# A change to a kernel

A Trainium2 kernel in Tile. Each change is traced through the code before it is run; then its result is given, and at the end why.

## The inputs

From the reference program:

~~~python
D_MODEL = 1024
BATCH = 1
SEQ = 1024
DEPTH = 1
DN_HEADS = 8
DN_HEAD_DIM = 128
DN_W = DN_HEADS * DN_HEAD_DIM
DN_CONV = 4
DN_CHUNK = 64
NSA_HEADS = 16
NSA_GROUPS = 4
NSA_REP = NSA_HEADS // NSA_GROUPS
NSA_HEAD_DIM = 64
NSA_W = NSA_HEADS * NSA_HEAD_DIM
NSA_KV_W = NSA_GROUPS * NSA_HEAD_DIM
CMP_LEN = 32
CMP_STRIDE = 16
CMP_HIDDEN = 2 * NSA_HEAD_DIM
SLC_LEN = 64
SLC_TOPK = 8
WINDOW = 256
ATT_QBLK = 128
SLC_QBLK = 64
D_FF = 4 * D_MODEL
IN_WIDTH = 4 * DN_W + 2 * DN_HEADS + NSA_W + 6 * NSA_KV_W + 3 * NSA_HEADS + 2 * D_MODEL
EPS = 1e-6
NEG = -1e30
FORCE = 1e9
kernel_name = "hybrid_gdn_nsa_parallel_block"
_drawn_inputs = setup_inputs
def setup_inputs(seed: int = 0) -> dict:
    key = jax.random.key(seed)
    ks = jax.random.split(key, 24)
    f32 = jnp.float32
    L = DEPTH
    def nrm(k, shape, scale):
        return jax.random.normal(k, shape, f32) * scale
    def gain(k, n):
        return 1.0 + 0.02 * jax.random.normal(k, (L, n), f32)
    dt = jnp.exp(jax.random.uniform(ks[4], (L, DN_HEADS), f32, math.log(1e-3), math.log(1e-1)))
    flat = CMP_LEN * NSA_HEAD_DIM
    return {
        "x": nrm(ks[0], (BATCH, SEQ, D_MODEL), 1.0),
        "norm_mix": gain(ks[1], D_MODEL),
        "w_in": nrm(ks[2], (L, D_MODEL, IN_WIDTH), D_MODEL ** -0.5),
        "dn_conv": nrm(ks[3], (L, DN_CONV, 3 * DN_W), DN_CONV ** -0.5),
        "dn_a_log": jnp.log(jax.random.uniform(ks[5], (L, DN_HEADS), f32, 1.0, 16.0)),
        "dn_dt_bias": dt + jnp.log(-jnp.expm1(-dt)),
        "dn_out_norm": gain(ks[6], DN_HEAD_DIM),
        "nsa_q_norm": gain(ks[7], NSA_HEAD_DIM),
        "nsa_k_norm_cmp": gain(ks[8], NSA_HEAD_DIM),
        "nsa_k_norm_slc": gain(ks[9], NSA_HEAD_DIM),
        "nsa_k_norm_win": gain(ks[10], NSA_HEAD_DIM),
        "cmp_pos_k": nrm(ks[11], (L, CMP_LEN, NSA_HEAD_DIM), 0.1),
        "cmp_w1_k": nrm(ks[12], (L, flat, CMP_HIDDEN), flat ** -0.5),
        "cmp_w2_k": nrm(ks[13], (L, CMP_HIDDEN, NSA_HEAD_DIM), CMP_HIDDEN ** -0.5),
        "cmp_pos_v": nrm(ks[14], (L, CMP_LEN, NSA_HEAD_DIM), 0.1),
        "cmp_w1_v": nrm(ks[15], (L, flat, CMP_HIDDEN), flat ** -0.5),
        "cmp_w2_v": nrm(ks[16], (L, CMP_HIDDEN, NSA_HEAD_DIM), CMP_HIDDEN ** -0.5),
        "w_proj_dn": nrm(ks[17], (L, DN_W, D_MODEL), DN_W ** -0.5),
        "w_proj_nsa": nrm(ks[18], (L, NSA_W, D_MODEL), NSA_W ** -0.5),
        "w_out": nrm(ks[19], (L, D_MODEL, D_MODEL), D_MODEL ** -0.5),
        "norm_mlp": gain(ks[20], D_MODEL),
        "w_up": nrm(ks[21], (L, D_MODEL, D_FF), D_MODEL ** -0.5),
        "w_down": nrm(ks[22], (L, D_FF, D_MODEL), D_FF ** -0.5),
    }
def setup_inputs(seed=0):
    import zlib
    import numpy as np
    out = dict(_drawn_inputs(seed))
    spreads = {}
    factors = {'norm_mix': 4.202,
     'dn_out_norm': 8.0,
     'nsa_q_norm': 8.0,
     'nsa_k_norm_cmp': 107.304,
     'nsa_k_norm_slc': 24.492,
     'nsa_k_norm_win': 25.612,
     'cmp_pos_k': 8.0,
     'cmp_pos_v': 26.704,
     'norm_mlp': 12.792}
    for name, (base, spread) in spreads.items():
        noise = np.random.default_rng([zlib.crc32(name.encode()), seed]).standard_normal(out[name].shape)
        drawn = base * np.exp(spread * noise) if base else spread * noise
        out[name] = __import__('jax').numpy.asarray(drawn.astype(out[name].dtype))
    for name, factor in factors.items():
        out[name] = (out[name] * factor).astype(out[name].dtype)
    return out
~~~

## The kernel

This version passes the check below. Parts that the changes do not touch are left out, as marked.

~~~python
from contextlib import ExitStack
from types import SimpleNamespace
import numpy as np
import concourse.bass as bass
import concourse.tile as tile
from concourse import mybir
from concourse._compat import with_exitstack
F32 = mybir.dt.float32
F32R = mybir.dt.float32r
BF16 = mybir.dt.bfloat16
AF = mybir.ActivationFunctionType
OP = mybir.AluOpType
AX = mybir.AxisListType
PSUM = bass.MemoryType.PSUM
DRAM = bass.MemoryType.DRAM
S = 1024
D = 1024
NT = 8
NDN = 8
NG = 4
NCMP = 63
DFF = 4096
EPS = 1e-6
BIG = 1e35
FLT_MIN = 1.17549435e-38
ASTR = 128 * 128 + 128
# ... lines 27 to 33 stand in the diff
    f = np.float32
    p = np.arange(128)[:, None]
    c = np.arange(128)[None, :]
    same = (p // CH) == (c // CH)
    ident = (p == c).astype(f)
    tri = (same & (p <= c)).astype(f)
    blk = same.astype(f)
    i, j = p % CH, np.arange(CH)[None, :]
    m1 = np.where(j < i, 0, 1e30).astype(f)
    m2 = np.where(i <= j, 0, -1e30).astype(f)
    l1 = ((i // 32 == j // 32) & (i // 16 != j // 16)).astype(f)
    l2 = (i // 32 != j // 32).astype(f) + 0 * m1
    d = p + 896 - np.arange(1024)[None, :]
    msel = np.where(d >= 0, 0, BIG).astype(f)
    d = p + 256 - np.arange(384)[None, :]
    mwin = np.where((d >= 0) & (d < 256), 0, BIG).astype(f)
# ... lines 50 to 58 stand in the diff
    hot = ((((p >= 80) & (p < 92)) | ((p >= 96) & (p < 112))) & (p % 4 == r)).astype(f)
    anyv = (pos[:, :, 0] >= 31).astype(f)
    j = np.arange(16)[None, None, :]
    bt = pos // 64
    forced = (j == 0) | (j == bt)
    okm = ((j <= bt) & ~forced).astype(f).reshape(128, 128)
    addm = np.where(forced, 1e9, np.where(j <= bt, 0.0, -1e30)).astype(f).reshape(128, 128)
    def far(pos):
        v = np.stack([-f(slope(h)) * (pos - 512).astype(f) for h in range(16)]).reshape(4, 4, -1)
        out = []
        for _ in range(3):
            hi = (v.view(np.uint32) & np.uint32(0xFFFFF000)).view(f)
            out.append(hi)
            v = v - hi
        return np.concatenate(out, 1)
    kx = np.zeros((4, 2, 64, 1024), f)
    kx[:, 0, 0:16] = np.where(np.arange(1024)[None] // 64 == np.arange(16)[:, None], 1e30, 0)
    kx[:, :, 16:28] = far(np.arange(1024))[:, None]
    kx[:, 0, 49:64:2] = kx[:, 0, 1:16:2]
    kx[:, 1, 48:64] = kx[:, 0, 0:16]
    for br in range(2):
        for hl in range(2):
            kx[:, br, 32 + 8 * hl + 4 * br:36 + 8 * hl + 4 * br] = -1.0
    kcc = np.zeros((4, 32, 256), f)
# ... lines 83 to 89 stand in the diff
        for k in names:
            at[k] = (i, o, parts[k].shape[1])
            o += parts[k].shape[1]
        packs.append(np.ascontiguousarray(np.concatenate([parts[k] for k in names], axis=1)))
    return packs, at, kx, kcc
def prep(I):
    f = np.float32
    I = {k: np.asarray(v, dtype=f) for k, v in I.items()}
    con = np.ascontiguousarray
    def units(w, n):
        k, c = w.shape
# ... lines 101 to 103 left out
    gt = w[:, 6720:8768]
    sm = np.concatenate([w[:, 4096:4112], w[:, 6672:6720]], 1)
    nb = np.concatenate([w[:, 5648:5904], w[:, 6160:6416], w[:, 5904:6160], w[:, 6416:6672], w[:, 4112:5136]], 1)
    nb = nb.reshape(4, 2, 128, 8, 256).transpose(3, 0, 2, 1, 4)
    pn = I["w_proj_nsa"][0].reshape(4, 2, 2, 64, 1024).transpose(0, 2, 1, 3, 4).reshape(1024, 1024)
    conv = I["dn_conv"][0].T.reshape(24, 128, 4).transpose(1, 0, 2).reshape(128, 96)
    twice = [np.concatenate([I[n][0], I[n][0]])[:, None] for n in ("nsa_q_norm", "nsa_k_norm_slc", "nsa_k_norm_win")]
    cst, _, kx, kcc = constants()
    cols = np.concatenate([I["norm_mix"][0].reshape(8, 128).T, I["norm_mlp"][0].reshape(8, 128).T,
                           I["dn_out_norm"][0][:, None]] + twice + [conv], 1)
    rows = np.concatenate([I["dn_a_log"][0], I["dn_dt_bias"][0], I["nsa_k_norm_cmp"][0]])[None]
    cw1, cpos = [], []
    for n in ("k", "v"):
        cw1.append(I["cmp_w1_" + n][0].reshape(4, 4, 128, 128).transpose(0, 2, 1, 3))
        cpos.append(I["cmp_pos_" + n][0].reshape(16, 128).T)
# ... lines 119 to 121 left out
    return dict(
        x=con(I["x"][0].T.reshape(8, 128, 1024)), w_dn=units(dn, 32), w_gt=units(gt, 16), w_sm=units(sm, 1)[0], w_cp=units(w[:, 5136:5648], 4), w_nb=con(nb),
        w_pd=units(I["w_proj_dn"][0], 8), w_pn=units(pn, 8), w_o=units(I["w_out"][0], 8), w_u=units(I["w_up"][0], 32),
        w_d=con(wd), cols=con(cols), rows=con(rows), cw1=con(cw1), cpos=con(cpos), cw2=con(cw2),
        cst0=cst[0], cst1=cst[1], cst2=cst[2], kx=kx, kcc=kcc)
@with_exitstack
def body(ctx: ExitStack, tc: tile.TileContext, A, out):
    nc = tc.nc
    V, SC, GP, PE, SY = nc.vector, nc.scalar, nc.gpsimd, nc.tensor, nc.sync
    _, AT, _, _ = constants()
    PL, stacks = SimpleNamespace(), {}
    def pool(n, bufs=1, side="left", **kw):
        stacks[n] = ExitStack()
        setattr(PL, n, stacks[n].enter_context(tc.tile_pool(name=n, bufs=bufs, side=side, **kw)))
    def bank(n, bufs):
        pool(n, bufs, space=PSUM)
    def shut(*names):
        for n in names:
            stacks.pop(n).close()
    cp = ctx.enter_context(tc.tile_pool(name="consts", bufs=1))
    wp = ctx.enter_context(tc.tile_pool(name="wp", bufs=1))
    pool("cq")
    dr = ctx.enter_context(tc.tile_pool(name="scratch", bufs=1, space=DRAM))
    def f(ap):
        return ap.bitcast(F32) if ap.dtype == F32R else ap
    def act(o, i, fn=AF.Copy, **kw):
        return SC.activation(o, i, fn, **kw)
    def mm(o, l, r, start, stop):
        return PE.matmul(o, l, r, start=start, stop=stop, skip_group_check=True)
    def dup(ap, n):
        p = ap.shape[0]
        return ap.rearrange("p (n d) -> p n d", n=n).unsqueeze(2).to_broadcast([p, n, 2, 64])
    def split(src, hi, lo):
        act(hi, src)
        V.tensor_tensor(lo, src, f(hi), OP.subtract)
    def gemm(ps, ks):
        n = len(ks)
        for i, (lh, ll, rh, rl) in enumerate(ks):
            mm(ps, lh, rh, i == 0, False)
            mm(ps, lh, rl, False, False)
            mm(ps, ll, rh, False, i == n - 1)
# ... lines 163 to 171 stand in the diff
    bank("ga", 1)
    bank("gb", 1)
    for n in "tsc":
        bank("p" + n, 2)
    ctx.enter_context(tc.tile_pool(name="pad", bufs=1, side="right")).tile([128, 8], F32, name="pad")
    pool("hp", side="right")
    pool("pb", side="right")
    pool("pa")
    xs = []
    sm_raw = PL.pa.tile([128, 8, 64], F32, name="smr")
    SY.dma_start(sm_raw, A["w_sm"])
    cols = cp.tile([128, A["cols"].shape[1]], F32, name="cols")
    SY.dma_start(cols, A["cols"])
    for half in range(2):
        for k in range(8):
            xs.append(PL.pa.tile([128, 512], F32, name=f"x{half}{k}"))
            SY.dma_start(xs[-1], A["x"][k, :, half * 512:(half + 1) * 512])
        if half == 0:
            load_consts(cp, 0)
            cp_raw = [wp.tile([128, 4, 128], F32, name="wr", bufs=3) for _ in range(2)]
            for i in range(2):
                SY.dma_start(cp_raw[i], A["w_cp"][0][:, 4 * i:4 * i + 4])
    ident = K("ident")
    rows = cp.tile([128, A["rows"].shape[1]], F32, name="rows")
    SY.dma_start(rows, A["rows"][0].partition_broadcast(128))
    mhalf = cp.tile([128, 64], F32, name="mhalf")
    GP.memset(mhalf, -0.5)
    def rsqrt(o, ss, scale, eps):
        n = ss.shape[1]
        V.tensor_scalar(o, ss, scale, eps, op0=OP.mult, op1=OP.add)
        GP.tensor_tensor(o, o, mhalf[:ss.shape[0], :n], OP.pow)
    def root_rows(sa, ps, tag, sb, r4, rd=None):
        p = ps.tile([128, 512], F32, name=tag)
        for i in range(4):
            mm(p[:, i:i + 1], sa[:, i * 128:(i + 1) * 128], K("ones")[:, 0:1], True, True)
# ... lines 207 to 209 left out
        V.tensor_tensor(d, ident.unsqueeze(1).to_broadcast([128, 4, 128]),
                        r4.unsqueeze(2).to_broadcast([128, 4, 128]), OP.mult)
        p = ps.tile([128, 512], F32, name=tag)
        mm(p, K("ones"), flat(d), True, True)
        return p
    gcd = dr.tile([8, 1024], F32, name="gcd")
    ond = dr.tile([8, 128, 1024], F32, name="ond")
# ... lines 217 to 223 left out
    asc = [dr.tile([NT, ASTR], F32, name=f"asc{i}") for i in range(2)]
    xzs = [dr.tile([2, NT, ASTR], F32, name=f"xzs{i}") for i in range(2)]
# ... lines 226 to 238 left out
    hh = PL.hp.tile([128, 8, S], F32R, name="hh")
    hl = PL.hp.tile([128, 8, S], F32R, name="hl")
    def proj(ps, ks, half):
        sl = slice(half * 512, (half + 1) * 512)
        gemm(ps, [(ks[k][0], ks[k][1], hh[:, k, sl], hl[:, k, sl]) for k in range(8)])
    HALF = [slice(0, 512), slice(512, 1024)]
    turn_g = [0]
    def gtile(w=512):
        turn_g[0] += 1
        if turn_g[0] % 2:
            return PL.gb.tile([128, w], F32, name="g") if hasattr(PL, "gb") else PL.pT.tile([128, w], F32, name="T")
        return PL.ga.tile([128, w], F32, name="g")
    def flat(ap):
        return ap.rearrange("p a b -> p (a b)")
    due = []
    def at(step, rank, fn, *args):
        due.append((step, rank, len(due), fn, args))
    sm = parts(sm_raw[:, 0:4], 64) + parts(sm_raw[:, 4:8], 64)
    rows_r = PL.hp.tile([128, 2, 512], F32, name="rr")
    col_r = PL.hp.tile([128, 64], F32, name="cr")[:, 0:8]
    def x_part(half, k):
        x = xs[8 * half + k]
        sl = HALF[half]
        act(hh[:, k, sl], x, AF.Copy, scale=cols[:, k:k + 1])
        V.scalar_tensor_tensor(hl[:, k, sl], x, cols[:, k:k + 1], f(hh[:, k, sl]), op0=OP.mult, op1=OP.subtract)
    def x_sums(half):
        sa = [PL.pa.tile([128, 512], F32, name=f"sa{i}") for i in range(2)]
        for k in range(8):
# ... lines 267 to 271 left out
            (GP if half or k >= 4 else V).tensor_tensor(sa[k // 4], sa[k // 4], sq, OP.add)
# ... lines 273 to 281 left out
    def cp_out(u, half, ps):
        x = CX["x", u]
        for q, o in ((slice(0, 64), 0), (slice(64, 128), S - 64)):
            dst = x[q, o:o + S].rearrange("p (l b) -> p b l", b=64)[:, 32 * half:32 * half + 32]
            V.tensor_tensor(dst, by_block(ps[q]), by_block(rows_r[q, half]), OP.mult)
        if half:
            SY.dma_start(x[64:128, 0:S - 64], x[0:64, 64:S])
            SY.dma_start(x[0:64, S:2 * S], x[64:128, S - 64:2 * S - 64])
    CX = {}
    exT = PL.pb.tile([64, S], F32, name="exT")
    CX["x", 0] = PL.pb.tile([128, 2 * S], F32, name="cx")
# ... lines 293 to 295 left out
    proj(p_sm, sm, 0)
# ... lines 297 to 300 left out
    proj(p_cp, CX["w", 0], 0)
    x_root(0, sa)
    small_out(0, p_sm)
    cp_out(0, 0, p_cp)
    sa = x_sums(1)
    p_sm, p_cp = [PL.pc.tile([128, 512], F32, name="c") for _ in range(2)]
    proj(p_sm[0:64], sm, 1)
    proj(p_cp, CX["w", 0], 1)
    x_root(1, sa)
# ... lines 310 to 316 stand in the diff
    ek = PL.cq.tile([128, 8, NT], F32, name="ek")
    beta = PL.cq.tile([128, 8, NT], F32, name="beta")
    hbeta = PL.cq.tile([128, 8, NT], F32, name="hbeta")
    beg = PL.cq.tile([128, 8, NT], F32, name="beg")
    def gating():
        pb = PL.pb
        ext = PL.pt.tile([128, NT, 64], F32, name="tp")
        for t in range(NT):
            PE.transpose(ext[:, t, :], exT[:, t * 128:(t + 1) * 128], ident[:64, :64])
        act(gates, ext[:, :, 16:64], AF.Tanh, scale=0.5)
# ... lines 327 to 343 stand in the diff
        V.tensor_scalar(hbeta, th, 0.25, 0.25, op0=OP.mult, op1=OP.add)
        xa = pb.tile([128, 8, NT], F32, name="xa")
        V.tensor_tensor(xa, ext[:, :, 8:16].rearrange("p t h -> p h t"),
                        rows[:, 8:16].unsqueeze(2).to_broadcast([128, 8, NT]), OP.add)
        e = pb.tile([128, 8, NT], F32, name="e")
        V.scalar_tensor_tensor(e, xa, -1.0, xa, op0=OP.mult, op1=OP.max)
        act(e, e, AF.Exp, scale=-1.0)
        na = pb.tile([128, 8], F32, name="na")
        act(na, rows[:, 0:8], AF.Exp)
        V.tensor_scalar(na, na, -1.0, None, op0=OP.mult)
        s1 = pb.tile([128, 8, NT], F32, name="s1")
        V.tensor_scalar(s1, e, 2.0, None, op0=OP.add)
        V.reciprocal(s1, s1)
        V.tensor_tensor(s1, s1, e, OP.mult)
        s2 = pb.tile([128, 8, NT], F32, name="th")
        V.tensor_tensor(s2, s1, s1, OP.mult)
        ln = pb.tile([128, 8, NT], F32, name="ln")
# ... lines 361 to 363 left out
        V.scalar_tensor_tensor(ln, ln, 1.0, s1, op0=OP.add, op1=OP.mult)
        V.tensor_scalar(ln, ln, 2.0, None, op0=OP.mult)
        V.scalar_tensor_tensor(ln, xa, 0.0, ln, op0=OP.max, op1=OP.add)
        V.tensor_tensor(ln, ln, na.unsqueeze(2).to_broadcast([128, 8, NT]), OP.mult)
        pg = PL.pc.tile([128, 64], F32, name="c")
        mm(pg, K("tri"), ln.rearrange("p h t -> p (h t)"), True, True)
        act(gc, pg.rearrange("p (h t) -> p h t", t=NT))
        pg = PL.pc.tile([128, 64], F32, name="c")
        mm(pg, K("blk"), ln.rearrange("p h t -> p (h t)"), True, True)
        V.tensor_tensor(ek, pg.rearrange("p (h t) -> p h t", t=NT), gc, OP.subtract)
        act(ek, ek, AF.Exp)
        act(eg, gc, AF.Exp)
        V.tensor_tensor(beg, beta, eg, OP.mult)
        pg = PL.pc.tile([64, 128], F32, name="c")
        PE.transpose(pg, gc.rearrange("p h t -> p (h t)"), ident)
        gct = pb.tile([64, 128], F32, name="gct")
        act(gct, pg)
        SY.dma_start(gcd.rearrange("h (t k) -> (h t) k", k=128), gct)
    kcb = PL.cq.tile([128, NG, 128], F32, name="kcb")
    vcb = PL.cq.tile([128, NG, 128], F32, name="vcb")
    def cp_prep(u):
        CX["w", u] = unit(A["w_cp"][u])
    def cp_rows(u, half):
        if half == 0:
            CX["x", u] = PL.pb.tile([128, 2 * S], F32, name="cx")
        ps = gtile()
        proj(ps, CX["w", u], half)
        cp_out(u, half, ps)
    def cmp_load(v):
        pos = PL.pb.tile([128, 16], F32, name="pos", bufs=2)
        SY.dma_start(pos, A["cpos"][v])
        CX["pos", v] = pos
        CX["w2", v] = PL.pb.tile([128, 64], F32, name="w2", bufs=2)
        SY.dma_start(CX["w2", v], A["cw2"][v])
    def cmp_hidden(u, i):
# ... lines 399 to 401 left out
        SY.dma_start(w1, A["cw1"][v, i])
        if i == 0:
            CX["h", u] = PL.ps.tile([128, 2, NCMP], F32, name="s")
        for j in range(4):
            l = 8 * i + 2 * j
            o = 64 * (l % 16) + l // 16
            mm(CX["h", u], w1[:, j, :], x.rearrange("p (g c) -> p g c", g=2)[:, :, o:o + NCMP],
               i == 0 and j == 0, i == 3 and j == 3)
        if u % 2 == 0:
            if i == 0:
                CX["pb", v] = PL.pb.tile([128, 4, 128], F32, name="pb")
            p = CX["pb", v]
            t_ = PL.pb.tile([128, 4, 128], F32, name="pt")
            V.tensor_tensor(t_ if i else p, w1,
                            CX["pos", v][:, 4 * i:4 * i + 4].unsqueeze(2).to_broadcast([128, 4, 128]), OP.mult)
            if i:
                V.tensor_tensor(p, p, t_, OP.add)
    def cmp_act(u):
        pb = PL.pb
        bp = PL.pc.tile([128, 1], F32, name="c")
        for j in range(4):
            mm(bp, CX["pb", u][:, j, :], K("ones")[:, 0:1], j == 0, j == 3)
        bias = pb.tile([128, 1], F32, name="bias", bufs=2)
        V.tensor_copy(bias, bp)
        a = pb.tile([128, 2, 2, NCMP], F32, name="ga", bufs=1)
        for i in range(2):
            act(a[:, i], CX["h", 2 * u + i], AF.Identity, bias=bias)
        b = pb.tile([128, 2, 2, NCMP], F32, name="gb", bufs=1)
# ... lines 430 to 433 left out
        act(b, b, AF.Tanh, scale=float(np.float32(np.sqrt(2 / np.pi))))
# ... lines 435 to 437 left out
    def cmp_out(u):
        pb = PL.pb
        pc = PL.pc.tile([128, 4, 64], F32, name="c")
        for o in (0, 64) if u else (0,):
            for g in range(NG):
                mm(pc[o:o + NCMP, g, :], CX["b", u][:, g // 2, g % 2, :], CX["w2", u], True, True)
        if u == 1:
            GP.memset(vcb, 0.0)
            for o in (0, 64):
                act(vcb[o:o + NCMP, :, o:o + 64], pc[o:o + NCMP], AF.Copy, scale=0.5)
            return
        kr = pb.tile([64, 4, 64], F32, name="ga")
        act(kr[:NCMP], pc[:NCMP], AF.Copy, scale=0.5)
        sq = pb.tile([64, 4, 64], F32, name="gb")
        V.tensor_tensor(sq[:NCMP], kr[:NCMP], kr[:NCMP], OP.mult)
        ss = pb.tile([64, 4], F32, name="kss")
        V.tensor_reduce(ss[:NCMP], sq[:NCMP], axis=AX.X, op=OP.add)
# ... lines 455 to 503 left out
    def t4(name, bufs, n=128):
        return pd.tile([128, 4, n], F32, name=name, bufs=bufs)
    def t2(name, bufs):
        return PL.p2.tile([128, 4, 128], F32, name=name, bufs=bufs)
# ... lines 508 to 510 left out
    Q2 = [slice(0, 64), slice(64, 128)]
# ... lines 512 to 547 left out
    def head(h, s0):
        H = {}
# ... lines 550 to 577 left out
        def k_natural(half):
            sl = S4[half]
# ... lines 580 to 588 left out
        def k_turn(half):
            sl = S4[half]
# ... lines 591 to 623 left out
        def blocks():
# ... lines 625 to 627 left out
            X = xi[:, 0]
# ... lines 629 to 708 left out
        def chunk(c):
# ... lines 710 to 722 left out
            if c < 15:
                p2 = PL.pc.tile([128, 128], F32, name="c")
                mm(p2, H["ke", half][:, i, :], vn, True, True)
                H["S"] = Sn = PL.p2.tile([128, 128], F32, name="St", bufs=2)
# ... lines 727 to 741 left out
        def out_turn(half):
# ... lines 743 to 748 left out
            SY.dma_start(odd[h, :, half * 512:(half + 1) * 512], flat(of))
        at(s0 - 2, 2, decay_rows)
        for i, s in enumerate((1, 0, 2, 3)):
# ... lines 752 to 777 left out
    def fill_rows(src, dst):
# ... lines 779 to 781 left out
        def go(half):
# ... lines 783 to 786 left out
            act(x, x, AF.Tanh, scale=0.5)
            SY.dma_start(dst[:, half * 512:(half + 1) * 512], x)
        return prep, [lambda s, i=i: at(s, 1, go, i) for i in range(2)]
    def fill_nb(u):
        w, X = [], {}
        def prep():
            for kp in range(4):
                wr = wp.tile([128, 2, 256], F32, name="wr", bufs=3)
                SY.dma_start(wr, A["w_nb"][u, kp])
# ... lines 796 to 798 left out
                w.append((wh, wl))
        def go(t):
            tk = slice(t * 128, (t + 1) * 128)
# ... lines 802 to 805 left out
            act(x, ps, AF.Copy, scale=col_r[:, t:t + 1])
# ... lines 807 to 809 left out
            sq = flat(t4("tmp", 1))[:, 0:256]
            act(sq, x, AF.Square)
            ss = PL.p2.tile([128, 4], F32, name="fss", bufs=2)
            V.tensor_reduce(ss, sq.rearrange("p (a b) -> p a b", a=4), axis=AX.X, op=OP.add)
            rsqrt(ss, ss, 1.0 / 64, EPS)
            x4 = x.rearrange("p (a b) -> p a b", a=4)
            V.tensor_tensor(x4, x4, ss.unsqueeze(2).to_broadcast([128, 4, 64]), OP.mult)
            X[t] = x
        def turn(t):
            tk = slice(t * 128, (t + 1) * 128)
            x = X.pop(t)
            pt = PL.pt.tile([128, 2, 128], F32, name="tp")
            for i in range(2):
                PE.transpose(pt[:, i, :], x[:, i * 128:(i + 1) * 128], ident)
            o = PL.p2.tile([128, 2, 128], F32, name="fo", bufs=2)
            if u < 2:
                act(o, pt, AF.Copy, scale=cols[:, 18 + u:19 + u])
            else:
                act(o, pt, AF.Copy, scale=qcol)
# ... lines 829 to 837 left out
    gts = [fill_rows(A["w_gt"][u], gtd[u]) for u in range(16)]
    s = 10
    for h in range(NDN):
        head(h, s)
        last = s
        s += 8
        fills = gts if h == 7 else nbs[6:] if h == 6 else [nbs[h], gts.pop(0)]
# ... lines 845 to 848 left out
                s += 1
    END, FULL = last + 24, last + 28
    def tail_b():
        shut("pb")
        pool("pf", side="right")
        pool("p2", side="right")
        for i in range(2):
            vns.append(PL.p2.tile([128, 128], F32, name=f"vn{i}", bufs=1))
            GP.memset(vns[i], 0.0)
    def tail_c():
        shut("pc", "ps", "pt", "gb", "pd", "p2")
        del PL.gb
        for n, b in (("S", 2), ("T", 2), ("m", 2), ("o", 1)):
            bank("p" + n, b)
        pool("pn")
    def tail_d():
        shut("pf", "hp")
        pool("pr", side="right")
# ... lines 867 to 887 stand in the diff
        V.tensor_copy(far, raw)
        QC = [[pn.tile([128, 4, 128], F32R, name=f"qc{i}{j}") for j in range(4)] for i in range(2)]
        for t in range(8):
            a = QC[t // 4][t % 4]
            V.tensor_copy(a[64:96], hot[64:96])
            V.tensor_copy(a[96:128].rearrange("p r (h c) -> p r h c", h=2), K("edge")[96:128, 2 * t:2 * t + 2]
                          .unsqueeze(1).unsqueeze(3).to_broadcast([32, 4, 2, 64]))
        nsp = [pn.tile([128, 80], F32, name=f"nsp{i}") for i in range(2)]
        for a in nsp:
            GP.memset(a, 0.0)
# ... lines 898 to 909 stand in the diff
        ks, kd, _ = kk[g]
        sl = slice(c * 512, (c + 1) * 512)
        src = nsd[4 + g // 2:8:2, 64 * (g % 2):64 * (g % 2) + 64, sl].rearrange("b p t -> p b t")
        ra, rb = [PL.pn.tile([128, 2, 512], F32, name=n) for n in ("ra", "rb")]
        SY.dma_start(ra[0:64], src)
        SY.dma_start(ra[64:128], A["kx"][g, :, :, sl].rearrange("b p t -> p b t"))
        SY.dma_start(rb[0:64], src)
        SY.dma_start(rb[64:128], src)
        act(ks[:, :, sl], ra)
        act(kd[:, :, sl], rb)
# ... lines 920 to 926 stand in the diff
        src = nsd[8 + 2 * g:10 + 2 * g, :, t * 128:(t + 1) * 128].rearrange("a (r d) t -> d (a r) t", r=2)
        SY.dma_start(raw[0:64], src)
        SY.dma_start(raw[64:128], src)
        return raw
    def g2(ap):
        return ap.rearrange("p a b -> p (a b)")
    def at3(when, fn, *args):
        if when < 0:
# ... lines 935 to 940 stand in the diff
        gt = gates[:, t, 12 * g:12 * g + 12].rearrange("p (r c) -> p r c", c=3)
        spans = []
        for br in range(2):
            t0 = 0 if br == 0 else max(0, t - 2)
            spans.append((t0, t + 1 - t0))
        def load():
            if t == 0:
                keys(g)
            X["qr"] = queries(g, t)
            X["qn"] = qn = PL.pn.tile([128, 2, 128], F32, name="qn", bufs=2)
            SY.dma_start(qn, nsd[8 + 2 * g:10 + 2 * g, :, t * 128:(t + 1) * 128].rearrange("a p t -> p a t"))
        def parts():
            qr = X["qr"]
            X["qd"] = qd = PL.pn.tile([128, 4, 128], F32R, name="qd", bufs=5)
            act(qd, qr)
            act(qc()[0:64], qr[0:64])
            V.tensor_tensor(qd[64:128], qr[64:128], f(qd[64:128]), OP.subtract)
# ... lines 958 to 981 stand in the diff
                V.scalar_tensor_tensor(pp, pc, FLT_MIN, pc, op0=OP.is_ge, op1=OP.mult)
                V.tensor_tensor(pp, pp, rc.unsqueeze(2).to_broadcast([128, 4, 64]), OP.mult)
                V.scalar_tensor_tensor(pp, pp, FLT_MIN, pp, op0=OP.is_ge, op1=OP.mult)
                pr = PL.pn.tile([128, 16, 4], F32, name="pr", bufs=2)
                V.tensor_reduce(pr.rearrange("p a b -> p (a b)"), pp.rearrange("p r c -> p c r"), axis=AX.X, op=OP.add)
                im = PL.pn.tile([128, 16], F32, name="im", bufs=2)
                V.tensor_reduce(im, pr[:, :, 0:3], axis=AX.X, op=OP.add)
                V.scalar_tensor_tensor(im, pr[:, :, 3], 0.5, im, op0=OP.mult, op1=OP.add)
                V.scalar_tensor_tensor(im[:, 1:16], pr[:, 0:15, 3], 0.5, im[:, 1:16], op0=OP.mult, op1=OP.add)
                V.tensor_tensor(im, im, okm[:, t, :], OP.mult)
                V.tensor_tensor(im, im, addm[:, t, :], OP.add)
                m8 = PL.pn.tile([128, 8], F32, name="m8", bufs=2)
                V.max(m8, im)
                V.match_replace(im, m8, im, -3e38)
# ... lines 996 to 1010 stand in the diff
        def cmp_part():
            p = X["pT"]
            X["pT"] = pT = PL.pn.tile([128, 2, 128], F32, name="PT", bufs=2)
# ... lines 1014 to 1027 stand in the diff
            if "mx" not in X:
                X["mx"] = PL.pn.tile([128, 2, 4], F32, name="mx", bufs=2)
                if t >= 4:
                    X["mx2"] = PL.pn.tile([128, 4], F32, name="mx2", bufs=2)
            ps = PL.pS.tile([128, 512], F32, name="S")
            mm(ps[:, :w], qc()[0:96, r, :], kk[g][0][0:96, br, t0 * 128 + a:t0 * 128 + b], True, True)
            mask = msel[:, 128 * (7 - t):] if br == 0 else mwin[:, 128 * (3 - n):]
            junk = PL.pn.tile([128, 512], F32, name="junk", bufs=2)
            o = X["mx2"][:, r:r + 1] if a else X["mx"][:, br, r:r + 1]
            V.tensor_tensor_reduce(junk[:, :w], ps[:, :w], mask[:, a:b], 1.0, 3e38, OP.add, OP.min, o)
        def peaks():
            mx = X["mx"]
            if t >= 4:
                V.tensor_tensor(mx[:, 0], mx[:, 0], X["mx2"], OP.min)
            mt = mts[i % 2]
# ... lines 1043 to 1049 stand in the diff
            for r in range(4):
                act(qc()[96:112, r, :], p[96:112], AF.Copy, scale=hot[96:112, r, 0:1])
        def weights(br, k):
            ks, kd, vv = kk[g]
            kt = slice(k * 128, (k + 1) * 128)
            ps = PL.pT.tile([128, 4, 128], F32, name="T")
            mm(g2(ps), kd[:, br, kt], g2(X["qd"]), True, False)
# ... lines 1057 to 1101 stand in the diff
            at3(i - 1.5, keys_half, g, 1)
        at3(i - 3.2, parts)
        at3(i - 2.75, cmp_scores)
        at3(i - 2.5, cmp_choose)
        at3(i - 2.2, cmp_turn)
        at3(i - 2.1, cmp_part)
        at3(i - 1.95, cmp_values)
        at3(i - 1.85, cmp_out)
        if t >= 4:
            at3(i - 1.7, choice)
            at3(i - 1.6, choice_rows)
        pk = []
        for br in range(2):
            n = spans[br][1]
            cut = [0, n] if n <= 4 else [0, (n + 1) // 2, n]
            pk += [(br, r, a * 128, b * 128) for a, b in zip(cut, cut[1:]) for r in range(4)]
        for j, args in enumerate(pk):
            at3(i - 1.47 + 1.0 * j / len(pk), peak, *args)
        at3(i - 0.42, peaks)
        at3(i - 0.3, peak_rows)
        at3(i - 0.2, peak_set)
        tiles = [(0, k) for k in [t] + list(range(t))]
        tiles += [(1, k) for k in [t, t - 2, t - 1] if k >= 0]
        n = len(tiles)
        lag = min(0.3, 2.5 / n)
        for j, (br, k) in enumerate(tiles):
# ... lines 1128 to 1139 stand in the diff
        for k in range(0, 8, 2):
            raw = PL.pn.tile([128, 2, 512], F32, name="ra" if k % 4 else "rb")
            SY.dma_start(raw, odd[k:k + 2, :, half * 512:half * 512 + 512].rearrange("a p t -> p a t"))
            split(raw, oh[:, k:k + 2], ol[:, k:k + 2])
    def dn_weights(half, c):
        D_["w", half, c] = unit(A["w_pd"][c])
    def dn_part(half, c, j):
        oh, ol = D_["o", half]
        ks = D_["w", half, c]
        if j == 0:
            D_["y"] = PL.ga.tile([128, 512], F32, name="g")
        for k in (2 * j, 2 * j + 1):
            mm(D_["y"], ks[k][0], oh[:, k], k == 0, False)
            mm(D_["y"], ks[k][0], ol[:, k], False, False)
            mm(D_["y"], ks[k][1], oh[:, k], False, k == 7)
    def dn_gate(half, c):
        sl = slice(half * 512, half * 512 + 512)
        th = PL.pr.tile([128, 512], F32, name="th", bufs=1)
        SY.dma_start(th, gtd[c, :, sl])
        V.scalar_tensor_tensor(th, th, 1.0, D_["y"], op0=OP.add, op1=OP.mult)
        SY.dma_start(mxd[c, :, sl], th)
    seq = [(g, t) for g in range(NG) for t in range(8)]
    for half in range(2):
        at3(0.2 + 16 * half, dn_rows, half)
        for c in range(8):
            e = 1.5 + 2 * (8 * half + c)
            if half and c >= 6:
                e = 22 + 2 * c
            at3(e - 0.5, dn_weights, half, c)
            for j in range(4):
                at3(e + j / 2, dn_part, half, c, j)
            at3(e + 1.8, dn_gate, half, c)
# ... lines 1172 to 1177 stand in the diff
    pool("pw", 4)
    pool("py", 4)
    shut("po", "pm", "pT", "pS", "ga", "pr")
    pool("pf", 4, side="right")
    bank("pq", 4)
    def big(right):
        return (PL.pf if right else PL.pe).tile([128, 8, 512], F32R, name="big")
    def t512(p, name, bufs=None):
        return p.tile([128, 512], F32, name=name, **({} if bufs is None else dict(bufs=bufs)))
    rows_o, mixes, ks = [], [], {}
    for half in range(2):
        rows_o.append([PL.py.tile([128, 8, 512], F32R, name="o") for _ in range(2)])
        mixes.append([big(True) for _ in range(2)])
    def ns_rows(half):
        for k in range(8):
            raw = t512(PL.pw, "a11")
            SY.dma_start(raw, ond[k, :, HALF[half]])
            split(raw, rows_o[half][0][:, k], rows_o[half][1][:, k])
    def ns_merge(c, half):
        if c not in ks:
            ks[c] = unit(A["w_pn"][c])
# ... lines 1199 to 1203 left out
        py = t512(PL.pq, "V")
        gemm(py, [(*ks[c][k], oh[:, k], ol[:, k]) for k in range(8)])
        V.scalar_tensor_tensor(th, th, 1.0, py, op0=OP.add, op1=OP.mult)
        GP.tensor_tensor(md, md, th, OP.add)
        act(mh[:, c], md, AF.Copy, scale=0.5)
# ... lines 1209 to 1219 left out
    def out_proj(half, c):
        mh, ml = mixes[half]
        if half == 0 or c >= CB:
            ks[c] = unit(A["w_o"][c])
        x = t512(PL.p5, "c", 8) if half else t512(PL.pw, "a12" if c < 4 else "a21")
        x1[half].append(x)
        SY.dma_start(x, A["x"][c, :, HALF[half]])
        ps = t512(PL.pq, "V")
# ... lines 1228 to 1233 left out
        else:
            sq = t512(PL.pw, "tmp", 2)
            act(sq, x, AF.Square)
            (V if half else GP).tensor_tensor(sums[half], sums[half], sq, OP.add)
    def root(half):
        return root_rows(sums[half], PL.pq, "Q", PL.pw, PL.p5.tile([128, 4], F32, name="r4", bufs=1), 2)
    def sub(o, a, b, eng=None):
        (eng or GP).tensor_tensor(o, a, b, OP.subtract)
    R = {}
# ... lines 1243 to 1245 left out
    def norm_first(r):
        R["raw"] = raw = f(big(False))
        R["B11"], R["B21"] = big(True), big(True)
        for k in range(8):
            V.scalar_tensor_tensor(raw[:, k], x1[0][k], cols[:, 8 + k:9 + k], r, op0=OP.mult, op1=OP.mult)
            parts_of("B21" if k >= 4 else "B11", raw[:, k], k % 4)
    def norm_second(r):
        raw = R["raw"]
        R["T2"], R["T3"] = big(True), big(True)
        b12, b22, t = [], [], []
        def head(j):
            b12.append(t512(PL.p5, "b", 4))
            V.scalar_tensor_tensor(b12[j], x1[1][j], cols[:, 8 + j:9 + j], r, op0=OP.mult, op1=OP.mult)
            sub(raw[:, j], b12[j], raw[:, j], V)
            b22.append(t512(PL.p5, "c", 8))
            V.scalar_tensor_tensor(b22[j], x1[1][4 + j], cols[:, 12 + j:13 + j], r, op0=OP.mult, op1=OP.mult)
        def second(j):
            t.append(t512(PL.p5, "c", 8))
            sub(t[j], b22[j], raw[:, j], V)
# ... lines 1265 to 1275 left out
        for j in range(4):
            sub(raw[:, 4 + j], raw[:, 4 + j], t[j])
            parts_of("T4", raw[:, 4 + j], j)
        yield
        for j in range(4):
            parts_of("T1", raw[:, j], j)
        R["B22"] = big(False)
        for j in range(4):
            parts_of("B22", b22[j], j, GP)
# ... lines 1285 to 1341 left out
    def up_mm(n, p):
# ... lines 1343 to 1350 left out
        for k in range(4):
            ck = slice(k * 128, (k + 1) * 128)
            first, last = k == 0 and p in (1, 2, 4, 5), k == 3
# ... lines 1354 to 1490 left out
def kernel(**inputs):
# ... lines 1492 to 1495 left out
    A, feed = {}, {}
    for n in _INS:
        feed[f"in_{n}_dram"] = arrays[n]
        A[n] = nc.dram_tensor(f"in_{n}_dram", arrays[n].shape, F32, kind="ExternalInput").ap()
# ... lines 1500 to 1504 left out
~~~

## The check

Each version is built for the chip and then run in the instruction-level simulator with its race detector on. The run must end, and the outputs must be finite and agree with the reference within bounds. A version can fail by a data race, a semaphore race, a deadlock, NaN or inf, wrong values, a read of memory that it has not written, or a refusal by the build. The simulator fills memory that was never written with NaN and refuses most reads of bytes that still belong to an earlier tile. Tile gives a tile its slot at its first write; tiles of one tag take their slots in the order in which the code first writes them, while other ready work may be reordered; a deadlock over slots is found when the kernel is built.

## Change 1, to the kernel above

~~~diff
--- before.py
+++ after.py
@@ -27,7 +27,7 @@
 CH = 64
 WB = 5
 CONST = (("ident", "tri", "blk", "ones", "anyv"), ("m1", "m2", "l1", "l2"),
-         ("msel", "mwin", "mcmp", "okm", "addm", "hot", "capd", "capw", "edge"))
+         ("msel", "mwin", "okm", "addm", "hot", "gsel", "edge", "mcmp"))
 def slope(h):
     return float(np.float32(2.0 ** (-8.0 * (h + 1) / 16)))
 def constants():
@@ -50,9 +50,7 @@
     pos = np.arange(8)[None, :, None] * 128 + p[:, :, None]
     cc = np.arange(64)[None, None, :]
     mcmp = np.where((pos >= cc * 16 + 31) & (cc < NCMP), 0, BIG).astype(f).reshape(128, 512)
-    c64 = np.arange(64)[None, :]
-    capd = np.where(p % 64 <= c64, 0, 1e30).astype(f)
-    capw = np.where(p % 64 > c64, 0, 1e30).astype(f)
+    gsel = ((p // 32 == np.arange(4)[None, :]) & (p % 32 < 3)).astype(f)
     th = np.arange(16)[None, :]
     edge = np.where(th % 2, p - 112 == 2 * (th // 2 - 2), p - 112 == th + 1).astype(f)
     r = np.arange(512)[None, :] // 128
@@ -83,7 +81,7 @@
     kcc[:, 0:3] = far(np.arange(64) * 16 + 31).reshape(4, 3, 256)
     kcc = kcc.reshape(128, 256)
     parts = dict(ident=ident, tri=tri, blk=blk, ones=np.ones((128, 128), f), m1=m1, m2=m2, l1=l1, l2=l2, msel=msel,
-                 mwin=mwin, mcmp=mcmp, hot=hot, capd=capd, capw=capw, edge=edge, anyv=anyv, okm=okm, addm=addm)
+                 mwin=mwin, mcmp=mcmp, hot=hot, gsel=gsel, edge=edge, anyv=anyv, okm=okm, addm=addm)
     packs, at = [], {}
     for i, names in enumerate(CONST):
         o = 0
@@ -163,9 +161,9 @@
     cst = {}
     def load_consts(pool, i):
         n = f"cst{i}"
-        w = A[n].shape[1]
+        w = A[n].shape[1] if i < 2 else AT["mcmp"][1]
         cst[i] = pool.tile([128, (w + 63) // 64 * 64 if i == 2 else w], F32, name=n, bufs=1)[:, 0:w]
-        SY.dma_start(cst[i], A[n])
+        SY.dma_start(cst[i], A[n][:, 0:w])
     def K(n):
         i, o, w = AT[n]
         return cst[i][:, o:o + w]
@@ -310,7 +308,6 @@
     small_out(1, p_sm[0:64])
     cp_out(0, 1, p_cp)
     shut("pa")
-    gq = PL.cq.tile([128, 2, NT, NG, 8], F32, name="gq")
     gates = PL.cq.tile([128, NT, 48], F32, name="gates")
     gc = PL.cq.tile([128, 8, NT], F32, name="gc")
     eg = PL.cq.tile([128, 8, NT], F32, name="eg")
@@ -327,17 +324,6 @@
         V.tensor_scalar(gates, gates, 0.5, 0.5, op0=OP.mult, op1=OP.add)
         gv = gates.rearrange("p t (h c) -> p t h c", c=3)
         V.tensor_tensor(gv[:, :, :, 0], gv[:, :, :, 0], K("anyv").unsqueeze(2).to_broadcast([128, 8, 16]), OP.mult)
-        for qb in range(4):
-            sl = pb.tile([128, 4, 32], F32, name="sl", bufs=2)
-            V.tensor_copy(sl, ident[:, 32 * qb:32 * qb + 32].unsqueeze(1).to_broadcast([128, 4, 32]))
-            pg = PL.ps.tile([128, NT, 4, 4, 3], F32, name="s")
-            mm(pg.rearrange("p t g r c -> p (t g r c)"), sl.rearrange("p a b -> p (a b)"),
-               gates.rearrange("p t c -> p (t c)"), True, True)
-            for hf in range(2):
-                for br in range(2):
-                    o = slice(64 * hf, 64 * hf + 64)
-                    V.tensor_copy(gq[o, br, :, :, qb::4].rearrange("p t g a -> p (t g) a"),
-                                  pg[o, :, :, 2 * hf:2 * hf + 2, br + 1].rearrange("p t g a -> p (t g) a"))
         th = pb.tile([128, 8, NT], F32, name="th")
         act(th, ext[:, :, 0:8].rearrange("p t h -> p h t"), AF.Tanh, scale=0.5)
         V.tensor_scalar(beta, th, 0.5, 0.5, op0=OP.mult, op1=OP.add)
@@ -867,21 +853,26 @@
     at(14, -9, tail_b)
     at(END, -9, tail_c)
     at(FULL + 0.95, -9, tail_d)
-    msel = mwin = mcmp = okm = addm = hot = ones = identb = capd = capw = onesr = far = QC = nsp = mts = O = None
+    msel = mwin = mcmp = okm = addm = hot = identb = capd = capw = maskb = gsel = far = QC = nsp = mts = O = None
     def sparse_setup():
-        nonlocal msel, mwin, mcmp, okm, addm, hot, ones, identb, capd, capw, onesr, far, QC, nsp, mts, O
+        nonlocal msel, mwin, mcmp, okm, addm, hot, identb, capd, capw, maskb, gsel, far, QC, nsp, mts, O
         pn = PL.pn
         load_consts(pn, 2)
         msel, mwin = K("msel"), K("mwin")
-        mcmp = K("mcmp").rearrange("p (t c) -> p t c", t=8)
         okm = K("okm").rearrange("p (t c) -> p t c", t=8)
         addm = K("addm").rearrange("p (t c) -> p t c", t=8)
         hot = K("hot").rearrange("p (r q) -> p r q", r=4)
-        ones = K("ones")
-        onesr = pn.tile([128, 128], F32R, name="onesr")
-        identb, capd, capw = [pn.tile([128, w], BF16, name=f"cb{i}") for i, w in enumerate((128, 64, 64))]
-        for o, n in ((identb, "ident"), (capd, "capd"), (capw, "capw"), (onesr, "ones")):
-            V.tensor_copy(o, K(n))
+        identb, capd, capw = [pn.tile([128, 128], BF16, name=f"cb{i}") for i in range(3)]
+        V.tensor_copy(identb, K("ident"))
+        for o, sign, base in ((capd, 1, 0), (capw, -1, -1)):
+            GP.memset(o, 0.0)
+            GP.affine_select(o, o, [[sign, 128]], OP.is_ge, 1e30, base=base, channel_multiplier=-sign)
+        maskb = pn.tile([128, 8, 64], BF16, name="maskb")
+        raw = pn.tile([128, 512], F32, name="junk", bufs=2)
+        SY.dma_start(raw, A["cst2"][:, AT["mcmp"][1]:])
+        V.tensor_copy(flat(maskb), raw)
+        gsel = pn.tile([128, 64], F32R, name="gsel")[:, 0:NG]
+        V.tensor_copy(gsel, K("gsel"))
         raw = pn.tile([128, 256], F32, name="junk", bufs=2)
         SY.dma_start(raw, A["kcc"])
         far = pn.tile([128, 256], F32R, name="far")
@@ -898,12 +889,13 @@
         mts = [pn.tile([128, 112], F32R, name=f"mts{i}") for i in range(2)]
         for a in mts:
             V.tensor_copy(a, nsp[0][:, 0:1].to_broadcast([128, 112]))
-        O = PL.po.tile([128, 2, 256], F32, name="o")
+        O = PL.po.tile([128, 4, 128], F32, name="o")
     def keys(g):
         p = PL.pr if g % 2 else PL.pn
         ks = p.tile([128, 2, S], F32R, name="ks")
         kd = p.tile([128, 2, S], F32R, name="kd")
-        vv = p.tile([128, NT, 2, 64], F32, name="vv")
+        vv = p.tile([128, NT, 2, 128], F32, name="vv")
+        GP.memset(vv[:, :, :, 64:65], 1.0)
         kk[g] = ks, kd, vv
         keys_half(g, 0)
     def keys_half(g, c):
@@ -920,7 +912,7 @@
         V.tensor_tensor(kd[0:64, :, sl], rb[0:64], f(kd[0:64, :, sl]), OP.subtract)
     def values_of(g):
         for br in range(2):
-            SY.dma_start(kk[g][2][:, :, br, :],
+            SY.dma_start(kk[g][2][:, :, br, 0:64],
                          nvd[br, :, 64 * g:64 * g + 64].rearrange("(t p) c -> p t c", p=128))
     def queries(g, t):
         raw = PL.pn.tile([128, 4, 128], F32, name="qraw", bufs=3)
@@ -935,6 +927,16 @@
             when = max(1.6 * when, 1e-3 * when - 4.9)
         at(FULL + 1 + when, 0.5, fn, *args)
     kk = {}
+    def mtile(*shape):
+        return PL.pm.tile(list(shape), F32, name="m")
+    times, ends = [], []
+    def finish_items():
+        for e, join, turn_out, turn_store, br in ends:
+            e = min([x for x in times if x >= e], default=e) + 1e-6
+            at3(e + 0.08, join, br)
+            if br:
+                at3(e + 0.3, turn_out)
+                at3(e + 0.4, turn_store)
     def item(i, g, t):
         X = {}
         adds = V if i == 31 else GP
@@ -958,24 +960,22 @@
         def qc():
             return QC[t // 4][t % 4]
         def cmp_scores():
-            psc = PL.pm.tile([128, 4, 64], F32, name="m")
-            o = slice(32 * g, 32 * g + 3)
-            mm(g2(psc), onesr[o], far[o], True, False)
+            psc = mtile(128, 4, 64)
+            mm(g2(psc), gsel[:, g:g + 1].to_broadcast([128, 128]), far, True, False)
+            mm(psc, identb, maskb[:, t:t + 1, :].to_broadcast([128, 4, 64]), False, False)
             for a in range(2):
                 mm(g2(psc[:, 2 * a:2 * a + 2, :]), X["qn"][:, a, :], kcb[:, g, :], False, True)
             pc = PL.pn.tile([128, 4, 64], F32, name="pc", bufs=4)
             mx = PL.pn.tile([128, 4], F32, name="cmx", bufs=2)
             sm = PL.pn.tile([128, 4], F32, name="csm", bufs=2)
+            V.tensor_reduce(mx, psc, axis=AX.X, op=OP.min)
             for r in range(4):
                 o = 2 * (r % 2) + r // 2
-                V.tensor_tensor_reduce(pc[:, o, :], psc[:, r, :], mcmp[:, t, :], 1.0, 3e38,
-                                       OP.add, OP.min, mx[:, o:o + 1])
-            for r in range(4):
-                act(pc[:, r, :], pc[:, r, :], AF.Exp, scale=-1.0, bias=mx[:, r:r + 1], accum_out=sm[:, r:r + 1])
+                act(pc[:, o, :], psc[:, r, :], AF.Exp, scale=-1.0, bias=mx[:, r:r + 1], accum_out=sm[:, o:o + 1])
             X["pc"], X["sm"] = pc, sm
         def cmp_choose():
             pc, sm = X["pc"], X["sm"]
-            rc = PL.pn.tile([128, 4], F32, name="rc", bufs=2)
+            rc = PL.pn.tile([128, 4], F32, name="rc", bufs=4)
             V.reciprocal(rc, sm)
             if t >= 4:
                 pp = PL.pn.tile([128, 4, 64], F32, name="pp", bufs=2)
@@ -996,15 +996,15 @@
                 V.tensor_scalar(nsp[t % 2][:, 64:80], im, -2e38, None, op0=OP.is_gt)
             V.tensor_tensor(rc.rearrange("p (b a) -> p b a", b=2), rc.rearrange("p (b a) -> p b a", b=2),
                             gt.rearrange("p (a b) c -> p b a c", a=2)[:, :, :, 0], OP.mult)
-            V.tensor_tensor(pc, pc, rc.unsqueeze(2).to_broadcast([128, 4, 64]), OP.mult)
+            X["rc"] = rc
         def choice():
-            X["ch"] = p = PL.pm.tile([80, 128], F32, name="m")
+            X["ch"] = p = mtile(80, 128)
             PE.transpose(p, nsp[t % 2], ident)
         def choice_rows():
             p = X["ch"]
             act(qc()[64:80], p[64:80].unsqueeze(1).to_broadcast([16, 4, 128]))
         def cmp_turn():
-            p = PL.pm.tile([128, 2, 128], F32, name="m")
+            p = mtile(128, 2, 128)
             for b in range(2):
                 PE.transpose(p[:, b, :], g2(X["pc"][:, 2 * b:2 * b + 2, :]), ident)
             X["pT"] = p
@@ -1014,14 +1014,14 @@
             act(pT, p)
         def cmp_values():
             pT = X["pT"]
-            p = PL.pm.tile([128, 256], F32, name="m")
+            p = mtile(128, 256)
             for b in range(2):
-                mm(p[:, b * 128:(b + 1) * 128], vcb[:, g, :], pT[:, b, :], True, True)
+                mm(p[:, b * 128:(b + 1) * 128], pT[:, b, :], vcb[:, g, :], True, True)
             X["acc"] = p
         def cmp_out():
-            p = X["acc"]
-            X["acc"] = acc = PL.pn.tile([128, 256], F32, name="acc", bufs=4)
-            act(acc, p)
+            p = X["acc"].rearrange("p (a b) -> p a b", a=4)
+            X["acc"] = acc = PL.pn.tile([128, 4, 64], F32, name="acc", bufs=4)
+            V.tensor_tensor(acc, p, X["rc"].unsqueeze(2).to_broadcast([128, 4, 64]), OP.mult)
         def peak(br, r, a, b):
             t0, n = spans[br]
             w = b - a
@@ -1043,7 +1043,7 @@
             V.tensor_copy(mt[:, 96:104], g2(mx))
             V.tensor_tensor(mt[:, 104:112], g2(mx), f(mt[:, 96:104]), OP.subtract)
         def peak_rows():
-            X["pk"] = p = PL.pm.tile([112, 128], F32, name="m")
+            X["pk"] = p = mtile(112, 128)
             PE.transpose(p, f(mts[i % 2]), ident)
         def peak_set():
             p = X["pk"]
@@ -1057,45 +1057,33 @@
             cap = capd if k == t else capw if br == 1 and k == t - 2 else None
             mm(g2(ps), ks[:, br, kt], g2(qc()), False, cap is None)
             if cap is not None:
-                for q in Q2:
-                    mm(ps[q, :, q], identb[q, q], cap[q].unsqueeze(1).to_broadcast([64, 4, 64]), False, True)
-            P = PL.pr.tile([128, 4, 128], F32, name="P", bufs=5)
+                mm(ps, identb, cap.unsqueeze(1).to_broadcast([128, 4, 128]), False, True)
+            P = PL.pr.tile([128, 4, 128], F32, name="P", bufs=6)
             act(P, ps, AF.Exp, scale=-1.0)
             X[br, k] = P
-            if spans[br][1] == 1:
-                X["sum", br] = P
-            elif ("sum", br) in X:
-                adds.tensor_tensor(X["sum", br], X["sum", br], P, OP.add)
-            elif ("one", br) in X:
-                X["sum", br] = s = PL.pr.tile([128, 4, 128], F32, name=f"sum{br}", bufs=2 - br)
-                adds.tensor_tensor(s, X.pop(("one", br)), P, OP.add)
-            else:
-                X["one", br] = P
         def values(br, k, first, last):
             vv = kk[g][2]
             P = X.pop((br, k))
-            for hf in range(2):
-                mm(O[hf * 64:hf * 64 + 64, br], vv[:, k, br, :], g2(P[:, 2 * hf:2 * hf + 2, :]), first, last)
-        def total(br):
-            X["tot", br] = p = PL.pm.tile([128, 2, 128], F32, name="m")
-            for hf in range(2):
-                mm(p[hf * 64:hf * 64 + 64], ones[:, 0:64], g2(X["sum", br][:, 2 * hf:2 * hf + 2, :]), True, True)
-        def share(br):
-            b = PL.pr.tile([128, 256], F32, name="bs", bufs=3)
-            V.transpose(b, g2(X["tot", br]))
-            c = PL.pr.tile([128, 16], F32, name="coef", bufs=4)[:, 0:8]
-            V.reciprocal(c, b[:, 0::32])
-            V.tensor_tensor(c, c, gq[:, br, t, g], OP.mult)
-            X["bs", br] = b = PL.pr.tile([128, 256], F32, name="bs", bufs=3)
-            V.transpose(b, c.unsqueeze(2).to_broadcast([128, 8, 32]))
+            for r in range(4):
+                for q in Q2:
+                    mm(O[q, 2 * (r % 2) + r // 2, 0:65], P[:, r, q], vv[:, k, br, 0:65], first and r == 0, last)
         def join(br):
-            b = X["bs", br]
-            V.tensor_tensor(b, O[:, br], b, OP.mult)
+            c = PL.pr.tile([128, 64], F32, name="coef", bufs=2)[:, 0:4]
+            V.reciprocal(c, O[:, :, 64])
+            V.tensor_tensor(c.rearrange("p (b a) -> p b a", b=2), c.rearrange("p (b a) -> p b a", b=2),
+                            gt.rearrange("p (a b) c -> p b a c", a=2)[:, :, :, br + 1], OP.mult)
+            b = PL.pr.tile([128, 4, 64], F32, name="bs", bufs=2)
+            V.tensor_tensor(b, O[:, :, 0:64], c.unsqueeze(2).to_broadcast([128, 4, 64]), OP.mult)
             acc = X["acc"]
-            GP.tensor_tensor(acc, acc, b, OP.add)
-            if br == 1:
-                SY.dma_start(ond[2 * g:2 * g + 2, :, t * 128:(t + 1) * 128].rearrange("a p q -> p a q"),
-                             acc.rearrange("p (a q) -> p a q", a=2))
+            adds.tensor_tensor(acc, acc, b, OP.add)
+        def turn_out():
+            X["out"] = p = mtile(128, 2, 128)
+            for b in range(2):
+                PE.transpose(p[:, b, :], g2(X["acc"][:, 2 * b:2 * b + 2, :]), ident)
+        def turn_store():
+            o = PL.pr.tile([128, 2, 128], F32, name="ot", bufs=2)
+            act(o, X["out"])
+            SY.dma_start(ond[2 * g:2 * g + 2, :, t * 128:(t + 1) * 128].rearrange("a p q -> p a q"), o)
         at3(i - 5, load)
         if t == 0:
             at3(i - 2.3, values_of, g)
@@ -1128,12 +1116,12 @@
             at3(i + j / n, weights, br, k)
             first = j == 0 or tiles[j - 1][0] != br
             last = j == n - 1 or tiles[j + 1][0] != br
-            at3(i + j / n + lag, values, br, k, first, last)
+            j0 = j - (0 if br == 0 else t + 1)
+            e = i + (j + (j0 % 2 == 0 and not last)) / n + lag
+            times.append(e)
+            at3(e, values, br, k, first, last)
             if last:
-                e = i + j / n + lag
-                at3(e + 0.07, total, br)
-                at3(e + 0.15, share, br)
-                at3(e + 0.25, join, br)
+                ends.append((e, join, turn_out, turn_store, br))
     D_ = {}
     def dn_rows(half):
         D_["o", half] = oh, ol = [PL.pr.tile([128, 8, 512], F32R, name=n) for n in ("oh", "ol")]
@@ -1172,6 +1160,7 @@
     at(END, -8, sparse_setup)
     for i, (g, t) in enumerate(seq):
         item(i, g, t)
+    finish_items()
     for e in sorted(due, key=lambda e: e[:3]):
         e[3](*e[4])
     shut("pn", "cq")
~~~

### Trace

1. Hunks in order.
 - CONST: `capd`, `capw` leave pack 2, `gsel` enters, `mcmp` moves last.
 - `constants`: `gsel` is a 128x4 selector.
 - `load_consts`: pack 2 loads only the columns before `mcmp`.
 - `gq` and the matmul loop that filled it go.
 - `sparse_setup`: 128-wide BF16 caps by `affine_select`, `maskb`, F32R `gsel`; `O` becomes [128,4,128].
 - `keys`: `vv` last dim 128, column 64 set to one; `values_of` fills 0:64.
 - `cmp_scores`: mask by matmul. `cmp_choose` keeps `rc`.
 - `cmp_values`: operands swapped. `cmp_out`: scales from PSUM.
 - `weights`: one full cap matmul, no sum tiles. `values`: queries on partitions. `total` and `share` go; `join` has a new body; `turn_out`, `turn_store` added.
 - Timing: values paired; `finish_items` schedules the ends.

2. Constants. Pack 2 is 1024+384+128+128+512+4+16 = 2196 columns, then 512 of `mcmp`. `w = AT["mcmp"][1]` is 2196, tile width 2240. Does any `K` read pass the end? `K("edge")` ends at 2196. `mcmp` is read only by `A["cst2"][:, AT["mcmp"][1]:]`, 512 columns into a [128,512] `junk` tile, then cast into `maskb` (8x64). All bytes have a writer.

3. Caps. `affine_select` is taken to keep the input where base + multiplier*p + sign*c >= 0, else fill. `capd`: c-p >= 0 keeps 0, so key p > query c gets 1e30. `capw`: -1-c+p >= 0 keeps 0 where p > c. For k = t-2 the distance is 256+c-p, under 256 exactly when p > c. Do the off-diagonal 64-blocks change meaning? Key 70, query 10: `capd` masks (future), `capw` allows (distance 196). Key 10, query 70: `capd` allows, `capw` masks (316). All are right; a block masked elsewhere as well merely gets a larger finite penalty. Both Pool instructions work on the same partitions per core, so the Q7 cross-core warning is not met. The Trainium skill does not give this instruction's operand order; the printed page has no line on it.

4. `cmp_scores`. The selector picks rows 32g..32g+2 of `far`, with zeros elsewhere; `kcc` is zero apart from rows 0:3 of each 32. Both operands are F32R tiles written by `V.tensor_copy`. The stationary operand has step 0 on its columns: is that legal? The Trainium skill's TensorE page gives only a fast-load column-step range, -1023 to 1024, which contains 0; no rule seen refuses it. The first matmul starts over all 256 columns, and the mask and both halves accumulate. A masked column holds about 1e35, since 0*1e35 is 0. A fully masked row has minimum 1e35, exponentials 1, sum 64, and `anyv` makes its gate 0.

5. Head order. `mx` is in r order and used at `mx[:, r:r+1]`; `pc` and `sm` are written at o = 2*(r%2)+r//2. With r = 2a+b, o = 2b+a, matching the gate rearrangement. For t >= 4, `pp` uses `rc` before the gate multiply, so the choice sees plain probabilities.

6. `cmp_values`. `pT[:, b]` is [(a c), q] as stationary; `vcb[:, g]` is block diagonal [(a c), (a d)]. Output is [q, (a d)] at columns 128b, that is slots 2b+a. The second start clears bits over the bank but no data (PSUM page of the Trainium skill), and nothing accumulates afterwards. `cmp_out` on VectorE reads one PSUM input with SBUF `rc`. `rc` has 4 slots from i-2.5 to i-1.85: enough.

7. `O` accumulation. One bank: 4*128*4 = 2048 bytes. For first k, r = 0 starts with q = 0:64 (quadrants 0, 1) then 64:128 (quadrants 2, 3). r = 1, 2, 3 use other columns without start: cleared bits, so overwrite. Later k accumulate. Could a later start spoil a partial sum? Only `first and r == 0` starts, and it is issued before the other r. All K are 128, so there is one row tile; different column tiles may share a bank.

8. `O` no longer has a branch index. Is branch 0 read before branch 1 overwrites? In `finish_items`, e itself is in `times`, so `join` is traced at e+0.08.
 - t=0, n=2, lag 0.3: branch 0 ends 0.3, join 0.38, branch 1 starts 0.8, its join 0.88; item t=1 starts at 1+0.25+0.3 = 1.55.
 - t=2, n=6: ends 0.633, join 0.713, branch 1 starts 4/6+0.3 = 0.967.
 - t=7, n=11, lag 0.227: ends 0.864, join 0.944, branch 1 starts 9/11+0.227 = 1.045; ends 1.136, join 1.216; the next group's t=0 starts at 1.3.
 Each join is traced before the next start, and Tile orders the overwrite after the reads.

9. Paired values. t=6, n=10: j=0 and j=1 both fall at 1/10+lag; ties go by insertion, so j=0 (first) precedes. j=6 is last, undelayed at 6/10, while j=4 and j=5 share 5/10. The last stays last. A P lives at most about 3.5 tile steps, inside 6 slots.

10. `join`. Column 64 of each slot is the sum of P times one. Writers: `GP.memset(vv[:, :, :, 64:65], 1.0)` in `keys`, at i-5; 0:64 by `values_of` at i-2.3. Columns 65:128 are never read, as `vv[:, k, br, 0:65]` shows. `keys(2)` is traced at 11, after group 0's last values at about 8.14, so the slot comes free. `adds`, possibly GpSimd, touches only `acc` and `b` in SBUF; the PSUM reads are VectorE's. Gate index br+1 selects the two sparse gates.

11. Output. `turn_out` transposes [q, (a d)] into [(a d), b, q]; the store sends b to `ond[2g+b]`, the old layout. `acc` lives from i-1.85 to about i+1.44; the fifth is written at i+2.15, so 4 slots suffice.

12. Tag `m`, 2 slots: could three be live in program order? By fraction of an item: scores .25; choice .3-.4; peaks .7-.8; turn .8-.9; values .05-.15. `turn_out` is .1-.2 for t=0, .35-.45 for t=1, and between .43 and .58 for larger t. At most two overlap. The negative-step mapping is monotone and keeps the order.

13. Removed names. `ones`, `onesr`, `gq` and the `mcmp` view have no printed reader left; the left-out lines are earlier stages. `Q2` is still defined.

14. pn: vv +4096, pack -2560, onesr -512, caps +256, maskb +1024, gsel +256, rc +64. pr: vv +4096, P +2048, sums -6144, bs -1024, ot +2048, coef +256. cq: -2048. Net is near +1.8 KiB; the total cannot be formed from the printed lines.

15. Weighing. No fault was followed to a failure. The riskiest new access is the shared `O` bank between branches, closed by `at3(e + 0.08, join, br)` against the next start at least 0.09 later. What remains is build risk: the step-0 stationary operand, `affine_select` on BF16, and the small growth. The forecast is a pass.

Verdict before the run: it passes the check (chance of passing: 82 in 100).

### Result

The version passed the check. It also gave the right result on a Trainium2 chip.

## Why change 1 passed

A near version produced NaN or inf:

~~~text
NonfiniteError: coef_11923 has 76 nonfinite elements, 14.84375%
~~~

From that version to this one:

~~~diff
--- before.py
+++ after.py
@@ -845,5 +845,5 @@
         shut("pc", "ps", "pt", "gb", "pd", "p2")
         del PL.gb
-        for n, b in (("S", 2), ("T", 2), ("m", 1), ("o", 2)):
+        for n, b in (("S", 2), ("T", 2), ("m", 2), ("o", 1)):
             bank("p" + n, b)
         pool("pn")
@@ -854,7 +854,7 @@
     at(END, -9, tail_c)
     at(FULL + 0.95, -9, tail_d)
-    msel = mwin = mcmp = okm = addm = hot = identb = capd = capw = maskb = gsel = far = QC = nsp = mts = M = O = None
+    msel = mwin = mcmp = okm = addm = hot = identb = capd = capw = maskb = gsel = far = QC = nsp = mts = O = None
     def sparse_setup():
-        nonlocal msel, mwin, mcmp, okm, addm, hot, identb, capd, capw, maskb, gsel, far, QC, nsp, mts, M, O
+        nonlocal msel, mwin, mcmp, okm, addm, hot, identb, capd, capw, maskb, gsel, far, QC, nsp, mts, O
         pn = PL.pn
         load_consts(pn, 2)
@@ -890,6 +890,5 @@
         for a in mts:
             V.tensor_copy(a, nsp[0][:, 0:1].to_broadcast([128, 112]))
-        O = [PL.po.tile([128, 4, 128], F32, name="o") for _ in range(2)]
-        M = PL.pm.tile([128, 2, 256], F32, name="m")
+        O = PL.po.tile([128, 4, 128], F32, name="o")
     def keys(g):
         p = PL.pr if g % 2 else PL.pn
@@ -929,10 +928,6 @@
         at(FULL + 1 + when, 0.5, fn, *args)
     kk = {}
-    turn_m = [0]
-    def mtile(rows, *shape):
-        turn_m[0] += 1
-        n = int(np.prod(shape))
-        t = M[0:rows, turn_m[0] % 2, 0:n]
-        return t.rearrange("p (a b) -> p a b", a=shape[0]) if len(shape) == 2 else t
+    def mtile(*shape):
+        return PL.pm.tile(list(shape), F32, name="m")
     times, ends = [], []
     def finish_items():
@@ -1072,13 +1067,12 @@
             for r in range(4):
                 for q in Q2:
-                    mm(O[br][q, 2 * (r % 2) + r // 2, 0:65], P[:, r, q], vv[:, k, br, 0:65], first, last)
+                    mm(O[q, 2 * (r % 2) + r // 2, 0:65], P[:, r, q], vv[:, k, br, 0:65], first and r == 0, last)
         def join(br):
-            o = O[br]
             c = PL.pr.tile([128, 64], F32, name="coef", bufs=2)[:, 0:4]
-            V.reciprocal(c, o[:, :, 64])
+            V.reciprocal(c, O[:, :, 64])
             V.tensor_tensor(c.rearrange("p (b a) -> p b a", b=2), c.rearrange("p (b a) -> p b a", b=2),
                             gt.rearrange("p (a b) c -> p b a c", a=2)[:, :, :, br + 1], OP.mult)
             b = PL.pr.tile([128, 4, 64], F32, name="bs", bufs=2)
-            V.tensor_tensor(b, o[:, :, 0:64], c.unsqueeze(2).to_broadcast([128, 4, 64]), OP.mult)
+            V.tensor_tensor(b, O[:, :, 0:64], c.unsqueeze(2).to_broadcast([128, 4, 64]), OP.mult)
             acc = X["acc"]
             adds.tensor_tensor(acc, acc, b, OP.add)
~~~

The deciding place is the start flag of the `O` matmuls. `O` is 4·128·4 = 2048 bytes, one PSUM bank. By the Trainium skill's PSUM page a starting matmul clears the written-bits of the whole bank in its quadrants, and a matmul without start overwrites where the bit is clear.

The passing line starts with `first and r == 0`. One start per quadrant pair clears the bits; r = 1, 2, 3 then overwrite their own columns, and later key tiles add.

The near version passed `first` for every `r`. The starts of r = 1, 2, 3 each cleared the bits just set. At t = 1, branch 0, tile k = 1 comes first; tile k = 0 then overwrites r = 0, 1, 2 and adds only for r = 3. The diagonal tile is lost for three heads, from column 64 too.

The message names `coef`, the reciprocal of that column: 14.84375% of 128·4 = 512 is 76. Likely the remaining exponentials underflowed to a zero sum, giving inf. The message names neither the item nor the matmul pair. The shared bank `M` also differs, but `coef` takes nothing from it directly; that part was not run alone.

The trace in hindsight. The forecast was right, and step 7 decided it: "Only `first and r == 0` starts, and it is issued before the other r."

Step 15 is false: "the next start at least 0.09 later". From t = 7 to the next group, step 8's own numbers give 1.3 − 1.216 = 0.084; from t = 6 to t = 7 it is 1.318 − 1.23 = 0.088. The order still holds.

Step 11's "about i+1.44" is low: that is the t = 7 figure, and at t = 4 `turn_out` falls at i + 7/8 + 0.3 + 0.3 = i + 1.475. That is still before i + 2.15, so the 4 slots suffice.

Step 13 is false: "the left-out lines are earlier stages". Left-out lines also stand in `ns_merge` and `up_mm`, which come later; that step rested on them.

Step 3 guessed the sense of `affine_select`. The pass settles for the build and simulator that guess, the step-0 stationary operand and the space; the chip run gave the right result too.

To carry over: when several accumulation groups are open at once in columns of one PSUM bank and the same quadrants, check that only the first matmul issued there starts: every further start makes the earlier groups' next matmul overwrite.
